# A change to a kernel

A Trainium2 kernel in Tile. Each change is traced through the code before it is run; then its result is given, and at the end why.

## The inputs

From the reference program:

~~~python
D_MODEL = 1024
BATCH = 1
SEQ = 256
DEPTH = 1
DEC_BATCH = 1
DEC_SEQ = 512
PAST_LEN = 128
RW = D_MODEL // 2
RN = 64
RH = RW // RN
DECAY_LORA = 64
AAA_LORA = 64
GATE_LORA = 160
GN_EPS = 64e-5
GW = D_MODEL - RW
GH = 4
GV = GW // GH
GK = GV // 2
GK_LORA = 16
GATE_NORM = 16.0
CHUNK = 64
GLA_EPS = 1e-5
R_COLS = 3 * RW + 2 * DECAY_LORA + 2 * AAA_LORA + GATE_LORA
G_COLS = 2 * GH * GK + GH * GV + GK_LORA + GH * GV
N_IN = R_COLS + G_COLS
N_MEM = 256
X_HEADS = 4
X_HD = D_MODEL // X_HEADS
D_FF = 4 * D_MODEL
NORM_EPS = 1e-6
kernel_name = 'hymba_rwkv7_gla_sandwich_encoder'
~~~

The reference program's inputs, by name, type and shape:

~~~text
x_prompt: float32 [1, 256, 1024]
x_sample: float32 [1, 512, 1024]
mem_prompt: float32 [1, 256, 1024]
mem_sample: float32 [1, 256, 1024]
g_mix_pre: float32 [1, 1024]
w_in: float32 [1, 1024, 3504]
mu_prev: float32 [1, 1952]
mu_next: float32 [1, 1952]
w0_f: float32 [1, 512]
w2_f: float32 [1, 64, 512]
w0_b: float32 [1, 512]
w2_b: float32 [1, 64, 512]
a0_f: float32 [1, 512]
a2_f: float32 [1, 64, 512]
a0_b: float32 [1, 512]
a2_b: float32 [1, 64, 512]
g2: float32 [1, 160, 512]
k_k: float32 [1, 512]
k_a: float32 [1, 512]
r_k: float32 [1, 8, 64]
lnx_w: float32 [1, 512]
lnx_b: float32 [1, 512]
gk2_f: float32 [1, 16, 256]
gkb_f: float32 [1, 256]
gk2_b: float32 [1, 16, 256]
gkb_b: float32 [1, 256]
gla_norm_w: float32 [1, 128]
w_out: float32 [1, 1024, 1024]
g_mix_post: float32 [1, 1024]
g_x_pre: float32 [1, 1024]
g_mem: float32 [1, 1024]
wq_x: float32 [1, 1024, 1024]
wkv_x: float32 [1, 1024, 2048]
wo_x: float32 [1, 1024, 1024]
g_x_post: float32 [1, 1024]
g_ffn_pre: float32 [1, 1024]
w_ff1: float32 [1, 1024, 4096]
w_ff2: float32 [1, 4096, 1024]
g_ffn_post: float32 [1, 1024]
~~~

## The kernel

This version passes the check below. Parts that the changes do not touch are left out, as marked.

~~~python
from contextlib import ExitStack
import concourse.bass as bass
import concourse.tile as tile
from concourse import mybir
from concourse.masks import make_identity
from concourse._compat import with_exitstack
F32 = mybir.dt.float32
F32R = mybir.dt.float32r
AF = mybir.ActivationFunctionType
ALU = mybir.AluOpType
PSUM = bass.MemoryType.PSUM
DRAM = bass.MemoryType.DRAM
PE = mybir.EngineType.PE
P = 128
D = 1024
KD = 8
T = 768
SEQS = ((0, 512), (512, 256))
NCH = 12
RW = 512
R_COLS = 1952
DFF = 4096
WBUFS = 3
X_SCALE = 256 ** -0.5
E_HALF = 0.6065306597126334
@with_exitstack
def kernel_body(ctx: ExitStack, tc: tile.TileContext, I, y_prompt, y_sample, stop=None, dbg=None):
# ... lines 28 to 30 left out
    pool = nc.gpsimd
    pe = nc.tensor
    dbg = dbg or {}
    def dma(out, in_):
        return nc.sync.dma_start(out=out, in_=in_)
    def order_after(ins, prev):
        if prev is not None:
            tc.add_manual_dep(
                ins.ins,
                prev.ins.name,
                mybir.DependencyInfo(mybir.DependencyClass.NoSync, mybir.DependencyReason.DATA),
                reason="psum group order",
            )
        return ins
    x_in = (I["x_sample"][0], I["x_prompt"][0])
    y_out = (y_sample[0], y_prompt[0])
    def x_rows(i):
        return x_in[0][i * P:(i + 1) * P, :] if i < 4 else x_in[1][(i - 4) * P:(i - 3) * P, :]
    def y_rows(i):
        return y_out[0][i * P:(i + 1) * P, :] if i < 4 else y_out[1][(i - 4) * P:(i - 3) * P, :]
    cp = ctx.enter_context(tc.tile_pool(name="cp", bufs=1))
    hp = ctx.enter_context(tc.tile_pool(name="hp", bufs=1))
    wp = ctx.enter_context(tc.tile_pool(name="wp", bufs=2))
    dp = ctx.enter_context(tc.tile_pool(name="dp", bufs=1, space=DRAM))
    ps = ctx.enter_context(tc.tile_pool(name="ps", bufs=1, space=PSUM))
    def psd(name):
        return ps.tile([P, 512], F32, tag="d", bufs=2, name=name)
    def psm(name):
        return ps.tile([P, 512], F32, tag="m", bufs=2, name=name)
    def psc(name):
        return ps.tile([P, 512], F32, tag="c", bufs=2, name=name)
    def psy(name):
        return ps.tile([P, 512], F32, tag="y", bufs=2, name=name)
    hT_hi = hp.tile([P, KD, T], F32R, tag="hh", name="hT_hi")
    hT_lo = hp.tile([P, KD, T], F32R, tag="hl", name="hT_lo")
    np1_cm = tc.tile_pool(name="np1", bufs=1)
    np1 = np1_cm.__enter__()
    xts = [np1.tile([P, D], F32, name=f"xt{i}") for i in range(6)]
    g_mix = np1.tile([P, D], F32, name="g_mix")
    for i, xt in enumerate(xts):
        dma(xt, x_rows(i))
        if i == 0:
            dma(g_mix, I["g_mix_pre"].broadcast_to([P, D]))
    ident = cp.tile([P, P], F32, name="ident")
    make_identity(nc, ident)
    ones_bd = cp.tile([P, P], F32, name="ones_bd")
# ... lines 77 to 79 left out
    ones_f = cp.tile([P, P], F32, name="ones_f")
    dve.memset(ones_f, 1.0)
    neg_half = cp.tile([P, 1], F32, name="neg_half")
    dve.memset(neg_half, -0.5)
    eps_kk = cp.tile([P, 1], F32, name="eps_kk")
    dve.memset(eps_kk, 1e-12)
    eps_gn = cp.tile([P, 1], F32, name="eps_gn")
    dve.memset(eps_gn, 64e-5)
    eps_gla = cp.tile([P, 1], F32, name="eps_gla")
    dve.memset(eps_gla, 1e-5)
    def tri_mask(name, cmp, step):
        m = cp.tile([P, 64], F32, name=name)
        pool.memset(m, 1.0)
        pool.affine_select(out=m[0:64, :], in_=m[0:64, :], compare_op=cmp, fill=0.0, base=0,
                           pattern=[[step, 64]], channel_multiplier=-step)
        dma(m[64:128, :], m[0:64, :])
        return m
    def bc(ap, n):
        return ap.unsqueeze(1).broadcast_to([ap.shape[0], n, ap.shape[1]])
    def fl(ap):
        return ap.rearrange("p a b -> p (a b)")
    def bl(ap, n):
        return ap.unsqueeze(2).broadcast_to([ap.shape[0], ap.shape[1], n])
    m_incl = (tri_mask("m_incl_f", ALU.is_ge, 1), tri_mask("m_incl_b", ALU.is_ge, -1))
    m_strict = (tri_mask("m_strict_f", ALU.is_gt, 1), tri_mask("m_strict_b", ALU.is_gt, -1))
    m_gla = cp.tile([P, 64], F32, name="m_gla")
    dma(m_gla[0:64, :], m_incl[0][0:64, :])
    dma(m_gla[64:128, :], m_incl[1][64:128, :])
    scan_mask = cp.tile([P, T], mybir.dt.bfloat16, name="scan_mask")
    dve.memset(scan_mask, 1.0)
    dve.memset(scan_mask[:, 0:T:64], 0.0)
    def split(hi, lo, src, lo_eng=None):
        act.activation(out=hi, in_=src, func=AF.Copy)
        (lo_eng or pool).tensor_tensor(out=lo, in0=src, in1=hi, op=ALU.subtract)
    nraw = [0]
    def load_split(src, hi, lo, lo_eng=None):
        for c0 in range(0, src.shape[-1], 512):
            cs = slice(c0, min(c0 + 512, src.shape[-1]))
            with tc.high_priority():
                raw = wp.tile([P, 512], F32, tag=("wr", "wh", "wl")[nraw[0] % 3], bufs=WBUFS, name="raw")[:, 0:cs.stop - c0]
                nraw[0] += 1
                dma(raw, src[:, cs])
                split(hi[:, cs], lo[:, cs], raw, lo_eng)
    def rstd_of(sp, src, eps, n, tag, junk=None):
        if junk is None:
            junk = sp.tile([P, n], F32, tag=tag + "j", bufs=1, name="junk")
        ss = sp.tile([P, 1], F32, tag=tag + "s", bufs=4, name="ss")
        act.activation(out=junk, in_=src, func=AF.Square, accum_out=ss)
        ms = sp.tile([P, 1], F32, tag=tag + "m", bufs=4, name="ms")
        pool.tensor_scalar(out=ms, in0=ss, scalar1=1.0 / n, scalar2=eps, op0=ALU.mult, op1=ALU.add)
        rs = sp.tile([P, 1], F32, tag=tag + "r", bufs=4, name="rs")
        pool.tensor_tensor(out=rs, in0=ms, in1=neg_half, op=ALU.pow)
        return rs
    def gain_row(sp, name, tag="grow"):
        g = sp.tile([P, D], F32, tag=tag, bufs=1, name="grow")
        dma(g, I[name].broadcast_to([P, D]))
        return g
    def pre_norm(sp, xt, tag, g, xn=None, junk=None):
        rs = rstd_of(sp, xt, 1e-6, D, tag, junk)
        if xn is None:
            xn = sp.tile([P, D], F32, tag=tag + "xn", bufs=2, name="xn")
        dve.scalar_tensor_tensor(out=xn, in0=xt, scalar=rs, in1=g, op0=ALU.mult, op1=ALU.mult)
        return xn
    def to_channels(xn, i, hi, lo, psf=psm):
        ts_ = slice(i * P, (i + 1) * P)
        for k0 in range(0, KD, 4):
            pt = psf("ptr")
            for k in range(4):
                pe.transpose(out=pt[:, k * P:(k + 1) * P], in_=xn[:, (k0 + k) * P:(k0 + k + 1) * P], identity=ident)
            pt = pt.rearrange("p (k x) -> p k x", k=4)
            act.activation(out=hi[:, k0:k0 + 4, ts_], in_=pt, func=AF.Copy)
            dve.tensor_tensor(out=lo[:, k0:k0 + 4, ts_], in0=pt, in1=hi[:, k0:k0 + 4, ts_], op=ALU.subtract)
    def load_block(parts, m, kd=KD, tag="w", kg=4, bufs=WBUFS, raw_bufs=WBUFS, pool_=None):
        sp = pool_ or wp
        res = []
        for k0 in range(0, kd, kg):
            with tc.high_priority():
                raw = sp.tile([P, kg, m], F32, tag=tag + "r", bufs=raw_bufs, name="wraw")
                for src, c0 in parts:
                    dma(raw[:, :, c0:c0 + src.shape[-1]], src[k0 * P:(k0 + kg) * P, :].rearrange("(k p) c -> p k c", p=P))
                hi = sp.tile([P, kg, m], F32R, tag=tag + "h", bufs=bufs, name="whi")
                lo = sp.tile([P, kg, m], F32R, tag=tag + "l", bufs=bufs, name="wlo")
                split(hi, lo, raw)
                res += [(hi[:, k, :], lo[:, k, :]) for k in range(kg)]
        return res
    def mm3(out, pairs):
        n = 3 * len(pairs)
        i = 0
        for (ah, al), (bh, bl) in pairs:
            for a, b in ((ah, bh), (ah, bl), (al, bh)):
                pe.matmul(out=out, lhsT=a, rhs=b, start=(i == 0), stop=(i == n - 1))
                i += 1
    def channels_product(w, m, hi, lo, seqs=SEQS, wc0=0):
        res = []
        for c0, n in seqs:
            pd = psd("pd")
            mm3(pd[0:m, 0:n], [((wh[:, wc0:wc0 + m], wl[:, wc0:wc0 + m]),
                                (hi[:, k, c0:c0 + n], lo[:, k, c0:c0 + n])) for k, (wh, wl) in enumerate(w)])
            res.append((c0, n, pd))
        return res
    for i, xt in enumerate(xts):
        to_channels(pre_norm(np1, xt, "n", g_mix), i, hT_hi, hT_lo)
    cv = cp.tile([P, P], F32, name="cv")
    mu0 = cp.tile([P, 16], F32, name="mu0")
    ka1 = cp.tile([P, 4], F32, name="ka1")
    rows = np1.tile([P, P], F32, name="rows")
# ... lines 186 to 188 left out
    def vec_rows(name, src, n):
        col[name] = nrow[0]
        dma(rows[nrow[0]:nrow[0] + n, :], src.rearrange("(b p) -> b p", p=P))
        nrow[0] += n
# ... lines 193 to 197 left out
        vec_rows(v, I[v][0], 4)
    vec_rows("r_k", I["r_k"][0].rearrange("h d -> (h d)"), 4)
    col["gkb"] = nrow[0]
    dma(rows[nrow[0]:nrow[0] + 4, 0:64], I["gkb_f"][0].rearrange("(h d) -> h d", d=64))
    dma(rows[nrow[0]:nrow[0] + 4, 64:128], I["gkb_b"][0].rearrange("(h d) -> h d", d=64))
    nrow[0] += 4
    vec_rows("gla_norm_w", I["gla_norm_w"][0], 1)
    assert nrow[0] <= P
    t = psm("cvp")
    pe.transpose(out=t[:, 0:P], in_=rows, identity=ident)
    dve.tensor_copy(out=cv, in_=t[:, 0:P])
    def cvc(name, i=0):
        return cv[:, col[name] + i:col[name] + i + 1]
    dve.tensor_tensor(out=mu0, in0=cv[:, col["mu_prev"]:col["mu_prev"] + 16],
                      in1=cv[:, col["mu_next"]:col["mu_next"] + 16], op=ALU.add)
    dve.tensor_scalar(out=mu0, in0=mu0, scalar1=-1.0, scalar2=1.0, op0=ALU.mult, op1=ALU.add)
    dve.tensor_scalar(out=ka1, in0=cv[:, col["k_a"]:col["k_a"] + 4], scalar1=-1.0, scalar2=1.0,
                      op0=ALU.mult, op1=ALU.add)
    np1_cm.__exit__(None, None, None)
    if "hT_hi" in dbg:
        dma(dbg["hT_hi"], hT_hi.bitcast(F32))
        dma(dbg["hT_lo"], hT_lo.bitcast(F32))
    if stop == "norm":
        return
    w_in = I["w_in"][0]
    lora = dp.tile([4, 5, P, T], F32, name="lora")
    gz = dp.tile([4, P, T], F32, name="gz")
    def w_cols(c0, n):
        return w_in[:, c0:c0 + n]
    def shift_evac(res, mu, dst, m=P):
        for c0, n, pd in res:
          with tc.high_priority():
            act.activation(out=dst(c0, n), in_=pd[0:m, 0:n], func=AF.Copy, scale=mu0[0:m, mu:mu + 1])
            o = dst(c0 + 1, n - 1)
            dve.scalar_tensor_tensor(out=o, in0=pd[0:m, 0:n - 1], scalar=cvc("mu_prev", mu)[0:m, :],
                                     in1=o, op0=ALU.mult, op1=ALU.add)
            o = dst(c0, n - 1)
            dve.scalar_tensor_tensor(out=o, in0=pd[0:m, 1:n], scalar=cvc("mu_next", mu)[0:m, :],
                                     in1=o, op0=ALU.mult, op1=ALU.add)
    with tc.tile_pool(name="lp", bufs=1) as lp:
        w2s = lp.tile([P, RW], F32, name="w2s")
        a2s = lp.tile([P, RW], F32, name="a2s")
        g2a = lp.tile([P, RW], F32, name="g2a")
        g2b = lp.tile([32, RW], F32, name="g2b")
        gk2s = lp.tile([48, 4, P], F32, name="gk2s")
        dma(w2s[0:64, :], I["w2_f"][0])
        dma(w2s[64:128, :], I["w2_b"][0])
        dma(a2s[0:64, :], I["a2_f"][0])
        dma(a2s[64:128, :], I["a2_b"][0])
        dma(g2a, I["g2"][0][0:128, :])
        dma(g2b, I["g2"][0][128:160, :])
        dma(gk2s[32:48, :, 0:64], I["gk2_f"][0].rearrange("r (h d) -> r h d", d=64))
        dma(gk2s[32:48, :, 64:128], I["gk2_b"][0].rearrange("r (h d) -> r h d", d=64))
        small = []
        for i, parts in enumerate((
            [(w_cols(1536, 128), 0)],
            [(w_cols(1664, 128), 0)],
            [(w_cols(1792, 128), 0)],
            [(w_cols(1920, 32), 0), (w_cols(2976, 16), 32)],
        )):
            m = 48 if i == 3 else P
            w = load_block(parts, m)
            st = lp.tile([m, T], F32, name=f"small{i}")
            shift_evac(channels_product(w, m, hT_hi, hT_lo), 12 + i,
                       lambda c0, n: st[:, c0:c0 + n], m)
            small.append(st)
        act.activation(out=small[0], in_=small[0], func=AF.Tanh)
        act.activation(out=small[2], in_=small[2], func=AF.Sigmoid)
        act.activation(out=small[3][0:32, :], in_=small[3][0:32, :], func=AF.Sigmoid)
        for p in range(4):
            cs = slice(p * P, (p + 1) * P)
            for kind in (0, 2):
                ots = [lp.tile([P, T], F32, tag="lo", bufs=6, name="lo_t") for _ in range(2)]
                wt, xt = (w2s, small[0]) if kind < 2 else (a2s, small[1])
                for c0, n in SEQS:
                    pts = [psm("lops"), psc("lops")]
                    for d, hs in enumerate((slice(0, 64), slice(64, 128))):
                        pe.matmul(out=pts[d][:, 0:n], lhsT=wt[hs, cs], rhs=xt[hs, c0:c0 + n], start=True, stop=True)
                    for d in range(2):
                        act.activation(out=ots[d][:, c0:c0 + n], in_=pts[d][:, 0:n], func=AF.Sigmoid,
                                       bias=cvc(("w0_f", "w0_b", "a0_f", "a0_b")[kind + d], p))
                for d in range(2):
                    dma(lora[p, kind + d], ots[d])
            ots = [lp.tile([P, T], F32, tag="lo", bufs=6, name="lo_t") for _ in range(2)]
            for c0, n in SEQS:
                pt, pz = psy("lops"), psd("gzps")
                pe.matmul(out=pt[:, 0:n], lhsT=g2a[:, cs], rhs=small[2][:, c0:c0 + n], start=True, stop=False)
                pe.matmul(out=pt[:, 0:n], lhsT=g2b[:, cs], rhs=small[3][0:32, c0:c0 + n], start=False, stop=True)
                pe.matmul(out=pz[:, 0:n], lhsT=gk2s[32:48, p, :], rhs=small[3][32:48, c0:c0 + n], start=True, stop=True)
                dve.tensor_copy(out=ots[0][:, c0:c0 + n], in_=pt[:, 0:n])
                dve.tensor_scalar(out=ots[1][:, c0:c0 + n], in0=pz[:, 0:n], scalar1=cvc("gkb", p), scalar2=None, op0=ALU.add)
            dma(lora[p, 4], ots[0])
            dma(gz[p], ots[1])
    if "lora" in dbg:
        dma(dbg["lora"], lora)
        dma(dbg["gz"], gz)
    if stop == "lora":
        return
    tc.keep_in_program_order(act.preload_act_table_set("natural_log_exp_and_others"))
    mixd = dp.tile([KD, P, T], F32, name="mixd")
    bond = dp.tile([4, P, T], F32, name="bond")
    ld = [dp.tile([32, 4, NCH, 32], F32, name=f"ld{d}") for d in range(2)]
    qd = [dp.tile([32, 4, NCH, 32], F32, name=f"qd{d}") for d in range(2)]
    td = [dp.tile([32, 4, NCH, 32], F32, name=f"td{d}") for d in range(2)]
    def slot(d, c):
        first, n = (0, 8) if c < 8 else (8, 4)
        i = (c - first) if d == 0 else (first + n - 1 - c)
        if i < 4:
            return 4 * i + (0 if c < 8 else 2) + d
        return 16 + 2 * (i - 4) + d
    def runs(chunks, d):
        out = []
        for c in chunks:
            s_ = slot(d, c)
            if out and out[-1][0] + len(out[-1][1]) == c and (
                    len(out[-1][1]) < 2 or s_ - out[-1][1][-1] == out[-1][1][1] - out[-1][1][0]):
                out[-1][1].append(s_)
            else:
                out.append((c, [s_]))
        res = []
        for c, sl in out:
            st = sl[1] - sl[0] if len(sl) > 1 else 1
            end = sl[-1] + (1 if st > 0 else -1)
            res.append((c, len(sl), slice(sl[0], None if end < 0 else end, st)))
        return res
    gqk = dp.tile([4, P, T], F32, name="gqk")
    ggd = dp.tile([4, P, T], F32, name="ggd")
    gvd = dp.tile([T, 512], F32, name="gvd")
    kvk = dp.tile([KD, P, 512], F32, name="kvk")
    kvv = dp.tile([4, P, D], F32, name="kvv")
    mems = (I["mem_sample"][0], I["mem_prompt"][0])
    wkv = I["wkv_x"][0]
    rkvd = dp.tile([2, 3, P, T], F32, name="rkvd")
    with tc.tile_pool(name="mp", bufs=1) as mp:
        ar, bkt, rbk, tts, tdz, px = [], [], [], [], [], []
        for d in range(2):
            ar.append(mp.tile([P, NCH, 3, 64], F32, name=f"ar{d}"))
            bkt.append(mp.tile([P, NCH, 2, 64], F32, name=f"bkt{d}"))
            rbk.append(mp.tile([P, NCH, P], F32, name=f"rbk{d}"))
            for i in range(2):
                t = mp.tile([P, NCH, 64], F32, name=f"tt{i}{d}")
                pool.memset(t, 0.0)
                tts.append(t)
            t = mp.tile([P, NCH, 32], F32, name=f"tdz{d}")
            pool.memset(t, 0.0)
            tdz.append(t)
            t = mp.tile([P, NCH, 65], F32, name=f"px{d}")
            pool.memset(t, 1.0)
            px.append(t)
        xv = mp.tile([P, 24, 2, 64], F32, name="xv")
        snf = mp.tile([P, 32, 32], F32, name="snf")
        sn = snf[0:112]
        sqf = mp.tile([P, 32, 32], F32, name="sqf")
        sq = sqf[0:112]
        sxf = mp.tile([P, 32, 32], F32, name="sxf")
        sx = sxf[0:112]
        stmp = mp.tile([112, 256], F32, name="stmp")
        pool.memset(sn, 0.0)
        def pt_(tag, shape=None, bufs=1):
            return mp.tile(shape or [P, T], F32, tag=tag, bufs=bufs, name=tag)
        def v3(ap, lo=0, hi=P):
            return ap[lo:hi, :].rearrange("p (c t) -> p c t", t=64)
        HS = (slice(0, 64), slice(64, 128))
        def rkv_block(p, i, dst):
            c0, mu = ((512, 4), (0, 0), (1024, 8))[i]
            w = load_block([(w_cols(c0 + p * P, P), 0)], P)
            shift_evac(channels_product(w, P, hT_hi, hT_lo), mu + p, dst)
        def rkv_early(p, i):
            ot = pt_("gd")
            rkv_block(p, i, lambda c, n: ot[:, c:c + n])
            dma(rkvd[p - 2, i], ot)
        def rkv(p):
            r_, k_ = pt_("r"), pt_("k")
            v_ = pt_("v", [P, T + 128])
            pool.memset(v_[:, 0:64], 0.0)
            pool.memset(v_[:, T + 64:T + 128], 0.0)
            for i, (t_, o) in enumerate(((k_, 0), (r_, 0), (v_, 64))):
                if p < 2:
                    rkv_block(p, i, lambda c, n: t_[:, o + c:o + c + n])
                else:
                    dma(t_[:, o:o + T], rkvd[p - 2, i])
            return dict(p=p, r=r_, k=k_, v=v_)
        def head_sums(src, fn):
            for c0, n in SEQS:
                pt = psm("hsum")
                pe.matmul(out=pt[:, 0:n], lhsT=ones_bd, rhs=src[:, c0:c0 + n], start=True, stop=True)
                fn(c0, n, pt)
        def decays(st, d):
# ... lines 386 to 405 left out
        def bk_of(pinv, nka, kd):
            b_ = mp.tile([P, NCH, 2, 64], F32, tag="bk", bufs=2, name="bk")
            dve.tensor_tensor(out=b_[0:64, :, 0, :], in0=v3(nka, 0, 64), in1=v3(pinv, 0, 64), op=ALU.mult)
            pool.tensor_tensor(out=b_[64:128, :, 1, :], in0=v3(nka, 64), in1=v3(pinv, 64), op=ALU.mult)
            dve.tensor_tensor(out=b_[0:64, :, 1, :], in0=v3(kd, 0, 64), in1=v3(pinv, 0, 64), op=ALU.mult)
            pool.tensor_tensor(out=b_[64:128, :, 0, :], in0=v3(kd, 64), in1=v3(pinv, 64), op=ALU.mult)
            return b_
        def lower(st, d):
            kkp, b_ = pt_("wa"), st["bk"][d]
            dve.tensor_tensor(out=v3(kkp), in0=v3(st["kk"]), in1=px[d][:, :, d:64 + d], op=ALU.mult)
            lt = mp.tile([P, NCH, 64], F32, tag="lsb", bufs=2, name="lsb")
            for c0, n in ((0, 8), (8, 4)):
                pm = psm("low").rearrange("p (c x) -> p c x", x=64)
                for c in range(n):
                    for h, hs in enumerate(HS):
                        pe.matmul(out=pm[hs, c, :], lhsT=b_[hs, c0 + c, h, :], rhs=v3(kkp, hs.start, hs.stop)[:, c0 + c, :],
                                  start=True, stop=True)
                act.activation(out=lt[:, c0:c0 + n, :], in_=pm[:, 0:n, :], func=AF.Copy)
            for j in range(4):
                dma(ld[d][:, j], lt[j * 32:(j + 1) * 32, :, (j % 2) * 32:(j % 2) * 32 + 32])
            st["lts"].append(lt)
        def prep(st):
            p = st["p"]
            kk, wa = pt_("kk"), pt_("wa")
            act.activation(out=wa, in_=st["k"], func=AF.Square, scale=cvc("k_k", p))
            dve.tensor_scalar(out=kk, in0=st["k"], scalar1=cvc("k_k", p), scalar2=None, op0=ALU.mult)
            head_sums(wa, lambda c0, n, pt: act.activation(out=wa[:, c0:c0 + n], in_=pt[:, 0:n], func=AF.Ln, bias=eps_kk))
            act.activation(out=wa, in_=wa, func=AF.Exp, scale=-0.5)
# ... lines 434 to 437 left out
            pcs = st["pcs"] = mp.tile([P, 24], F32, tag="pcs", bufs=2, name="pcs")
            for d in range(2):
# ... lines 440 to 444 left out
                for c, n, sl in runs(range(NCH), d):
                    pool.tensor_scalar(out=pcs[:, sl], in0=px[d][:, c:c + n, 64 if d == 0 else 0], scalar1=1.0, scalar2=None,
                                       op0=ALU.mult)
        def bonus(st):
            p, kds = st["p"], st["kds"]
            dve.scalar_tensor_tensor(out=kds, in0=kds, scalar=cvc("r_k", p), in1=st["r"], op0=ALU.mult, op1=ALU.mult)
            head_sums(kds, lambda c0, n, pt: dve.tensor_tensor(
                out=kds[:, c0:c0 + n], in0=pt[:, 0:n], in1=st["v"][:, 64 + c0:64 + c0 + n], op=ALU.mult))
            dma(bond[p], kds)
        GROUPS = ((0, 0), (1, 4), (0, 8), (1, 8), (0, 4), (1, 0))
        def ar_group(st, d, c):
            cs = slice(c, c + 4)
            ts_ = slice(c * 64, c * 64 + 256)
            kk, r_, a_ = st["kk"][:, ts_], st["r"][:, ts_], ar[d]
            dve.tensor_tensor(out=a_[0:64, cs, 0, :], in0=v3(kk, 0, 64), in1=px[d][0:64, cs, d:64 + d], op=ALU.mult)
            pool.tensor_tensor(out=a_[64:128, cs, 2, :], in0=v3(kk, 64), in1=px[d][64:128, cs, d:64 + d], op=ALU.mult)
            pool.tensor_tensor(out=a_[:, cs, 1, :], in0=v3(r_), in1=px[d][:, cs, 1 - d:65 - d], op=ALU.mult)
        def scores(b_, d, c):
            a_, cs = ar[d], slice(c, c + 4)
            sa = psc("sca").rearrange("p (u x) -> p u x", u=4)
            sb = psc("scb").rearrange("p (u x) -> p u x", u=4)
            for u in range(4):
                pe.matmul(out=sa[:, u, :], lhsT=fl(b_[0:64, c + u]), rhs=fl(a_[0:64, c + u, 0:2, :]),
                          start=True, stop=True)
                pe.matmul(out=sb[:, u, :], lhsT=fl(b_[64:128, c + u]), rhs=fl(a_[64:128, c + u, 1:3, :]),
                          start=True, stop=True)
            dve.tensor_tensor(out=a_[64:128, cs, 0, :], in0=sa[64:128, :, 0:64], in1=bc(m_strict[d][64:128, :], 4), op=ALU.mult)
            dve.tensor_tensor(out=rbk[d][:, cs, 0:64], in0=sa[:, :, 64:128], in1=bc(m_incl[d], 4), op=ALU.mult)
            dve.tensor_tensor(out=a_[0:64, cs, 2, :], in0=sb[0:64, :, 64:128], in1=bc(m_strict[d][0:64, :], 4), op=ALU.mult)
            dve.tensor_tensor(out=rbk[d][:, cs, 64:128], in0=sb[:, :, 0:64], in1=bc(m_incl[d], 4), op=ALU.mult)
            for h in range(2):
                pt = psc("bktp")[:, 0:256].rearrange("p (c x) -> p c x", c=4)
                for u in range(4):
                    pe.transpose(out=pt[:, u, :], in_=fl(b_[HS[h], c + u]), identity=ident[HS[h], HS[h]])
                act.activation(out=bkt[d][:, cs, h, :], in_=pt, func=AF.Copy)
        def inverses(st):
            flat = fl
            tt = st["tt"] = tts[st["p"] % 2::2]
            dma(sn[0:48], ld[0].rearrange("s b c t -> (b c) s t"))
# ... lines 484 to 500 left out
            for d in range(2):
                for j in range(4):
                    rs = slice(j * 32, j * 32 + 32)
                    dma(tt[d][rs, :, (j % 2) * 32:(j % 2) * 32 + 32], qd[d][:, j])
                    if j % 2 == d:
                        dma(tdz[d][rs], td[d][:, j])
        def join(st):
            tt, lts = st["tt"], st["lts"]
            fts = []
            for d in range(2):
                o1 = 32 - 32 * d
                pm = psc("merge1")[:, 0:NCH * 32].rearrange("p (c x) -> p c x", x=32)
                for c in range(NCH):
                    for hs in HS:
                        pe.matmul(out=pm[hs, c, :], lhsT=lts[d][hs, c, :], rhs=tdz[d][hs, c, :], start=True, stop=True)
                ft = sqf[:, 12 * d:12 * d + 12, :]
                for h in (0, 64):
                    act.activation(out=ft[h + o1:h + o1 + 32], in_=pm[h + o1:h + o1 + 32], func=AF.Copy)
                fts.append(ft)
            for d in range(2):
                o0, o1 = 32 * d, 32 - 32 * d
                pn = psc("merge2")[:, 0:NCH * 32].rearrange("p (c x) -> p c x", x=32)
                for c in range(NCH):
                    for h in (0, 64):
                        ks_ = slice(h + o1, h + o1 + 32)
                        pe.matmul(out=pn[h + o0:h + o0 + 32, c, :], lhsT=fts[d][ks_, c, :], rhs=tt[d][ks_, c, o1:o1 + 32],
                                  start=True, stop=True)
                for h in (0, 64):
                    dve.tensor_copy(out=tt[d][h + o0:h + o0 + 32, :, o1:o1 + 32], in_=pn[h + o0:h + o0 + 32])
        def products(st):
# ... lines 531 to 537 left out
            for w0 in range(0, 13, 4):
                nw = min(4, 13 - w0)
                pv = psc("pv").rearrange("p (w x) -> p w x", x=P)
                for w in range(w0, w0 + nw):
                    pe.transpose(out=pv[:, w - w0, :], in_=v_[:, w * 64:w * 64 + 128], identity=ident)
                for d in range(2):
                    for c, n, sl in runs([w for w in range(w0, w0 + nw) if w < NCH], d):
# ... lines 545 to 547 left out
        def recurrence(st):
            pcs, tt = st["pcs"], st["tt"]
            yb = st["yb"] = (psy("ys"), psy("yp"))
            last = [None, None]
            count = [0, 0]
            total = (2 * (8 * 2 * 2 - 2), 2 * (4 * 2 * 2 - 2))
            def ymm(seq, **kw):
                ins = pe.matmul(start=(count[seq] < 2), stop=(count[seq] >= total[seq] - 2), **kw)
                last[seq] = order_after(ins, last[seq])
                count[seq] += 1
            def evac(h, out, in_):
                if h == 0:
                    act.activation(out=out, in_=in_, func=AF.Copy)
                else:
                    dve.tensor_copy(out=out, in_=in_)
            for i in range(8):
# ... lines 564 to 567 left out
                rh = mp.tile([P, 4, 64], F32, tag="rh", bufs=1, name="rh")
                for h, hs in enumerate(HS):
                    pr = psc("rhs").rearrange("p (u x) -> p u x", x=64)
                    for u, (s_, d, c) in enumerate(units):
                        pe.matmul(out=pr[hs, u, :], lhsT=ar[d][:, c, 2 * h, :], rhs=xv[:, base + u, h, :], start=True, stop=True)
                    evac(h, rh[hs, 0:nu], pr[hs, 0:nu])
                sp_ = mp.tile([P, 4, 64], F32, tag="sp", bufs=1, name="sp")
                if i > 0:
                    for u, (s_, d, c) in enumerate(units):
                        for h, hs in enumerate(HS):
                            ymm(s_, out=yb[s_][hs, (c - 8 * s_) * 64:(c - 8 * s_) * 64 + 64], lhsT=xv[hs, base + u, h, :],
                                rhs=ar[d][hs, c, 1, :])
                    if nn:
                        for h, hs in enumerate(HS):
                            pool.tensor_tensor(out=sp_[hs, 0:nn], in0=xv[hs, base:base + nn, h, :],
                                               in1=bl(pcs[hs, base:base + nn], 64), op=ALU.mult)
                for h, hs in enumerate(HS):
                    pu = psc("u").rearrange("p (u x) -> p u x", x=64)
                    for u, (s_, d, c) in enumerate(units):
                        pe.matmul(out=pu[hs, u, :], lhsT=tt[d][hs, c, :], rhs=rh[hs, u, :], start=True, stop=True)
                    evac(h, xv[hs, base:base + nu, h, :], pu[hs, 0:nu])
                if nn:
                    pss = psc("s").rearrange("p (u x) -> p u x", x=64)
                    for u, (s_, d, c) in enumerate(units[0:nn]):
                        for h, hs in enumerate(HS):
                            pe.matmul(out=pss[hs, u, :], lhsT=bkt[d][:, c, h, :], rhs=xv[:, base + u, h, :],
                                      start=True, stop=True)
                    t1 = mp.tile([P, 4, 64], F32, tag="rh", bufs=1, name="t1")
                    dve.tensor_tensor(out=t1[:, 0:nn], in0=pss[:, 0:nn], in1=bl(pcs[:, base:base + nn], 64), op=ALU.mult)
                    for h, (hs, eng) in enumerate(zip(HS, (dve, pool))):
                        to = xv[hs, nb:nb + nn, h, :]
                        if i > 0:
                            eng.tensor_tensor(out=to, in0=t1[hs, 0:nn], in1=sp_[hs, 0:nn], op=ALU.add)
                        else:
                            eng.tensor_scalar(out=to, in0=t1[hs, 0:nn], scalar1=1.0, scalar2=None, op0=ALU.mult)
                for u, (s_, d, c) in enumerate(units):
                    for h in range(2):
                        ymm(s_, out=yb[s_][HS[h], (c - 8 * s_) * 64:(c - 8 * s_) * 64 + 64],
                            lhsT=xv[:, base + u, h, :], rhs=rbk[d][:, c, h * 64:h * 64 + 64])
        def finish(st):
            p, yb = st["p"], st["yb"]
            pa, pb = pt_("wc"), pt_("wb")
            for s_, (c0, n) in enumerate(SEQS):
                act.activation(out=pa[:, c0:c0 + n], in_=yb[s_][:, 0:n], func=AF.Copy)
            head_sums(pa, lambda c0, n, pt: dve.scalar_tensor_tensor(
# ... lines 613 to 626 left out
        def gla_dense(g, i):
# ... lines 628 to 630 left out
            for c, n, pd in channels_product(w, P, hT_hi, hT_lo):
                with tc.high_priority():
                    act.activation(out=ot[:, c:c + n], in_=pd[:, 0:n], func=AF.Copy)
            if g < 3:
# ... lines 635 to 637 left out
            for c, n in SEQS:
                pt = psd("gvt")
                for j in range(0, n, P):
                    pe.transpose(out=pt[:, j:j + P], in_=ot[:, c + j:c + j + P], identity=ident)
                with tc.high_priority():
                    dve.tensor_copy(out=vt[:, c:c + n], in_=pt[:, 0:n])
            dma(gvd.rearrange("(j p) e -> p j e", p=P)[:, :, i * P:(i + 1) * P], vt.rearrange("p (j e) -> p j e", e=P))
        def gla_head(h, slot_):
            odd = h % 2
            qs, ks, z = slot_(0), slot_(14 if odd else 1), slot_(15 if odd else 2)
            hr = slice((h % 2) * 64, (h % 2) * 64 + 64)
            for half in (slice(0, 64), slice(64, 128)):
                dma(qs[half], gqk[h // 2, hr])
                dma(ks[half], gqk[2 + h // 2, hr])
# ... lines 652 to 654 left out
            vd = slot_(8, 2).rearrange("p (c e) -> p c e", e=P)
            for half in (slice(0, 64), slice(64, 128)):
                dma(vd[half], gvd.rearrange("(c s) e -> s c e", s=64)[:, :, h * P:(h + 1) * P])
            e1, b16 = slot_(3), slot_(4)
# ... lines 659 to 670 left out
            dec = mp.tile([P, NCH], F32, tag="dec", bufs=2, name="dec")
            pool.tensor_scalar(out=dec[0:64], in0=g3(eb[0:64])[:, :, 63], scalar1=1.0, scalar2=None, op0=ALU.mult)
            pool.tensor_scalar(out=dec[64:128], in0=g3(eb[64:128])[:, :, 0], scalar1=1.0, scalar2=None, op0=ALU.mult)
            dve.tensor_tensor(out=ks, in0=ks, in1=ei, op=ALU.mult)
            dve.scalar_tensor_tensor(out=qs, in0=qs, scalar=0.125, in1=eb, op0=ALU.mult, op1=ALU.mult)
# ... lines 676 to 678 left out
            for c0, n in SEQS:
                pf, pb_ = psd("gsf"), psd("gsb")
                for c in range(0, n, 64):
                    cc = slice(c0 + c, c0 + c + 64)
                    pe.matmul(out=pf[0:64, c:c + 64], lhsT=ks[0:64, cc], rhs=qs[0:64, cc], start=True, stop=True)
                    pe.matmul(out=pb_[64:128, c:c + 64], lhsT=ks[64:128, cc], rhs=qs[64:128, cc], start=True, stop=True)
                dve.tensor_tensor(out=g3(at[0:64, c0:c0 + n]), in0=g3(pf[0:64, 0:n]), in1=bc(m_gla[0:64], n // 64), op=ALU.mult)
                dve.tensor_tensor(out=g3(at[64:128, c0:c0 + n]), in0=g3(pb_[64:128, 0:n]), in1=bc(m_gla[64:128], n // 64),
                                  op=ALU.mult)
            kt = slot_(5).rearrange("p (c e) -> p c e", e=P)
            for c0, n in SEQS:
                pt = psd("gkt")
                for j in range(0, n, P):
                    pe.transpose(out=pt[:, j:j + P], in_=kdec[:, c0 + j:c0 + j + P], identity=ident)
                act.activation(out=kt[:, c0 // P:(c0 + n) // P, :], in_=pt[:, 0:n].rearrange("p (j x) -> p j x", x=P), func=AF.Copy)
            sg = slot_(10, 2).rearrange("p (c e) -> p c e", e=P)
            pds = {}
            for c0 in range(0, NCH, 4):
                for par in range(2):
                    pt = psd("gds").rearrange("p (c e) -> p c e", e=P)
                    for c in (c0 + par, c0 + par + 2):
                        rs = slice(par * 64, par * 64 + 64)
                        pe.matmul(out=pt[:, (c - c0) // 2, :], lhsT=kt[rs, c // 2, :], rhs=vn[rs, c // 2, :], start=True, stop=True)
                        pds[c] = pt[:, (c - c0) // 2, :]
                    act.activation(out=sg[:, c0 + par:c0 + 4:2, :], in_=pt[:, 0:2, :], func=AF.Copy)
# ... lines 704 to 715 left out
            for c0, n in SEQS:
                po = psd("go")
                prev = None
                for c in range(0, n, 64):
                    cc = (c0 + c) // 64
                    tk = slice(c0 + c, c0 + c + 64)
                    prev = order_after(pe.matmul(out=po[:, c:c + 64], lhsT=st[:, cc, :], rhs=qs[:, tk],
                                                 start=(c == 0), stop=False), prev)
                    prev = order_after(pe.matmul(out=po[:, c:c + 64], lhsT=vd[:, cc, :], rhs=at[:, tk],
                                                 start=False, stop=(c == n - 64)), prev)
                act.activation(out=oa[:, c0:c0 + n], in_=po[:, 0:n], func=AF.Copy)
            act.activation(out=ob, in_=oa, func=AF.Square)
            for c0, n in SEQS:
                pt = psd("gsum")
                pe.matmul(out=pt[:, 0:n], lhsT=ones_f, rhs=ob[:, c0:c0 + n], start=True, stop=True)
                act.activation(out=ob[:, c0:c0 + n], in_=pt[:, 0:n], func=AF.Ln, bias=eps_gla, scale=1.0 / 128)
            act.activation(out=ob, in_=ob, func=AF.Exp, scale=-0.5)
# ... lines 733 to 742 left out
        def memory_blocks():
            mh = hp.tile([P, KD, 512], F32R, tag="hh", name="mem_hi")
            ml = hp.tile([P, KD, 512], F32R, tag="hl", name="mem_lo")
            g, *xts = (fl(t) for t in (sxf, snf, sqf))
            junk = mp.tile([P, D], F32, tag="bk", bufs=2, name="junk")
            dma(g, I["g_mem"].broadcast_to([P, D]))
            for i in range(4):
                xt = xts[i % 2]
                dma(xt, mems[i // 2][(i % 2) * P:(i % 2) * P + P, :])
                pre_norm(mp, xt, "mn", g, xt, junk)
                to_channels(xt, i, mh, ml, psd)
            for b in range(16):
                w = load_block([(wkv[:, b * P:(b + 1) * P], 0)], P)
                (_, _, pd), = channels_product(w, P, mh, ml, seqs=((0, 512),))
                if b >= KD:
                    ot = pt_("gd")
                    with tc.high_priority():
                        act.activation(out=ot[:, 0:512], in_=pd, func=AF.Copy)
                    pd = psd("kvt")
                    for j in range(4):
                        pe.transpose(out=pd[:, j * P:(j + 1) * P], in_=ot[:, j * P:(j + 1) * P], identity=ident)
                ot = pt_("r")[:, 0:512]
                with tc.high_priority():
                    act.activation(out=ot, in_=pd, func=AF.Copy)
                if b < KD:
# ... lines 768 to 775 left out
        def ahead(p):
            st = rkv(p)
            with tc.high_priority(offset=2000):
                prep(st)
                bonus(st)
                inverses(st)
            return st
        st, prev = ahead(0), None
        for f, i, j in early.pop(0):
            f(i, j)
        for p in range(npair):
            cur = st
            with tc.high_priority(offset=4000):
                products(cur)
                join(cur)
# ... lines 791 to 797 left out
            elif p == 2:
                ga = hp.tile([P, 8 * T], F32, tag="hh", name="gla_a")
                gb = hp.tile([P, 8 * T], F32, tag="hl", name="gla_b")
                for h in range(4):
                    gla_head(h, lambda i, n=1: (ga if i < 8 else gb)[:, (i % 8) * T:(i % 8 + n) * T])
            else:
                memory_blocks()
            with tc.high_priority(offset=4000):
                recurrence(cur)
            prev = cur
# ... lines 808 to 817 left out
    x1d = dp.tile([T, D], F32, name="x1d")
    x2d = dp.tile([T, D], F32, name="x2d")
    def load_half(sp, w, c0, kd=KD, kg=2, bufs=4):
        return load_block([(w[:, c0:c0 + 512], 0)], 512, kd=kd, tag="W", kg=kg, bufs=bufs, raw_bufs=2, pool_=sp)
    def tokens_product(w, hi, lo, i, kd=KD):
        pd = psd("pd")
        ts_ = slice(i * P, (i + 1) * P)
        mm3(pd, [((hi[:, k, ts_], lo[:, k, ts_]), w[k]) for k in range(kd)])
        return pd
    def post_norm(sp, mo, g, res, out):
        rs = rstd_of(sp, mo, 1e-6, D, "pn")
        dve.scalar_tensor_tensor(out=mo, in0=mo, scalar=rs, in1=g, op0=ALU.mult, op1=ALU.mult)
        dve.tensor_tensor(out=out, in0=mo, in1=res, op=ALU.add)
    def load_rows(sp, w, ks):
        res = {}
        for k in ks:
            hi = sp.tile([P, D], F32R, name=f"W_hi{k}")
            lo = sp.tile([P, D], F32R, name=f"W_lo{k}")
            load_split(w[k * P:(k + 1) * P, :], hi, lo)
            res[k] = (hi, lo)
        return res
    def out_projection(sp, wt, h, res_rows, g_post, xd, g_pre):
        g, gp = gain_row(sp, g_post), gain_row(sp, g_pre, "gpre")
        hh = hp.tile([P, KD, T], F32R, tag="hh", name="hT_hi")
        hl = hp.tile([P, KD, T], F32R, tag="hl", name="hT_lo")
        for i in range(6):
            ts_ = slice(i * P, (i + 1) * P)
            res = sp.tile([P, D], F32, tag="res", bufs=2, name="res")
            dma(res, res_rows(i))
            mo = sp.tile([P, D], F32, tag="mo", bufs=2, name="mo")
            ss = sp.tile([P, 2], F32, tag="ss2", bufs=2, name="ss2")
            pds = []
            for half in range(2):
                cs = slice(half * 512, half * 512 + 512)
                pd = (psd, psy)[i % 2]("po")
                mm3(pd, [((h[k][0][:, ts_], h[k][1][:, ts_]), (wt[k][0][:, cs], wt[k][1][:, cs])) for k in wt])
                with tc.high_priority():
                    act.activation(out=mo[:, cs], in_=pd, func=AF.Square, scale=1.0 / 32, accum_out=ss[:, half:half + 1])
                pds.append((pd, cs))
            with tc.high_priority():
                ms = sp.tile([P, 1], F32, tag="ms2", bufs=2, name="ms2")
                pool.tensor_scalar(out=ms, in0=ss[:, 0:1], scalar1=ss[:, 1:2], scalar2=1e-6, op0=ALU.add, op1=ALU.add)
                rs = sp.tile([P, 1], F32, tag="rs2", bufs=2, name="rs2")
                pool.tensor_tensor(out=rs, in0=ms, in1=neg_half, op=ALU.pow)
                for pd, cs in pds:
                    dve.scalar_tensor_tensor(out=mo[:, cs], in0=pd, scalar=rs, in1=g[:, cs], op0=ALU.mult, op1=ALU.mult)
                dve.tensor_tensor(out=res, in0=mo, in1=res, op=ALU.add)
                dma(xd[ts_, :], res)
                to_channels(pre_norm(sp, res, "pn", gp, mo, mo), i, hh, hl, (psm, psc)[i % 2])
        return hh, hl
    with tc.tile_pool(name="op1", bufs=1) as op1:
        order = (4, 5, 6, 7, 0, 1, 2, 3)
        mix = {}
        for k in order:
            mix[k] = tuple(op1.tile([P, T], F32R, name=f"mix_{n}{k}") for n in ("hi", "lo"))
            load_split(mixd[k], *mix[k], lo_eng=dve)
        hT_hi, hT_lo = out_projection(op1, load_rows(op1, I["w_out"][0], order), mix, x_rows, "g_mix_post", x1d,
                                      "g_x_pre")
# ... lines 876 to 880 left out
    with tc.tile_pool(name="ao", bufs=1) as ao:
        oh = ao.tile([P, KD, T], F32R, name="oh")
        ol = ao.tile([P, KD, T], F32R, name="ol")
        ap_cm = tc.tile_pool(name="ap", bufs=2)
        ap = ap_cm.__enter__()
        def queries(h):
            qh = ap.tile([P, 2, T], F32R, tag="qh", name="qh")
            ql = ap.tile([P, 2, T], F32R, tag="ql", name="ql")
            for b in range(2):
                w = load_block([(wq[:, (2 * h + b) * P:(2 * h + b + 1) * P], 0)], P)
                for c0, n, pd in channels_product(w, P, hT_hi, hT_lo):
                    with tc.high_priority():
                        act.activation(out=qh[:, b, c0:c0 + n], in_=pd[:, 0:n], func=AF.Copy)
                        dve.tensor_tensor(out=ql[:, b, c0:c0 + n], in0=pd[:, 0:n], in1=qh[:, b, c0:c0 + n], op=ALU.subtract)
            return qh, ql
        ahead_q = queries(0)
        wo = load_rows(ao, I["wo_x"][0], range(3))
        for h in range(4):
            (kh, kl), (vh, vl) = [[ap.tile([P] + sh, F32R, tag=t + x, bufs=1, name=t + x) for x in "hl"]
                                  for t, sh in (("k", [2, 512]), ("v", [4, 256]))]
            for i in range(4):
                raw = ap.tile([P, 512], F32, tag="kvr", bufs=2, name="kvr")
# ... lines 903 to 913 left out
            for s_, (c0, n) in enumerate(SEQS):
                ms = slice(s_ * 256, s_ * 256 + 256)
                pts = []
                for i in range(c0 // P, (c0 + n) // P):
# ... lines 918 to 920 left out
                    mx = ap.tile([P, 1], F32, tag="mx", bufs=4, name="mx")
                    dve.tensor_reduce(out=mx, in_=pm[:, 0:256], axis=mybir.AxisListType.X, op=ALU.max)
                    nm = ap.tile([P, 1], F32, tag="nm", bufs=4, name="nm")
                    pool.tensor_scalar(out=nm, in0=mx, scalar1=-X_SCALE, scalar2=None, op0=ALU.mult)
                    pr = ap.tile([P, 256], F32, tag="pr", bufs=6, name="pr")
                    sm = ap.tile([P, 1], F32, tag="sm", bufs=4, name="sm")
                    act.activation(out=pr, in_=pm[:, 0:256], func=AF.Exp, scale=X_SCALE, bias=nm, accum_out=sm)
                    rc = ap.tile([P, 1], F32, tag="rc", bufs=4, name="rc")
# ... lines 929 to 931 left out
                th = ap.tile([P, 2, 512], F32R, tag="th", bufs=1, name="th")
                tl = ap.tile([P, 2, 512], F32R, tag="tl", bufs=1, name="tl")
# ... lines 934 to 948 left out
        with tc.tile_pool(name="op2", bufs=1) as op2:
# ... lines 950 to 956 left out
    with tc.tile_pool(name="fp", bufs=1) as fp:
        acc = fp.tile([P, 6, D], F32, name="acc")
        g = gain_row(fp, "g_ffn_post")
        for f in range(8):
            uh = fp.tile([P, 4, T], F32R, tag="uh", bufs=2, name="uh")
            ul = fp.tile([P, 4, T], F32R, tag="ul", bufs=2, name="ul")
            for b in range(4):
                w = load_block([(I["w_ff1"][0][:, (4 * f + b) * P:(4 * f + b + 1) * P], 0)], P)
                for c0, n, pd in channels_product(w, P, hT_hi, hT_lo):
                    rl = fp.tile([P, 512], F32, tag="rl", bufs=2, name="rl")
# ... lines 967 to 971 left out
            for half, i in ((h, i) for h in range(2) for i in range(6)) if f < 7 else ((h, i) for i in range(6) for h in range(2)):
                if f == 7 and not half:
                    res = fp.tile([P, D], F32, tag="res", bufs=2, name="res")
# ... lines 975 to 984 left out
_INS = [
# ... lines 986 to 990 left out
_OUTS = [(1, 256, 1024), (1, 512, 1024)]
def kernel(**inputs):
# ... lines 993 to 997 left out
    for name in _INS:
        a = np.ascontiguousarray(inputs[name])
        arrays[f"in_{name}_dram"] = a
        aps[name] = nc.dram_tensor(f"in_{name}_dram", a.shape, mybir.dt.from_np(a.dtype), kind="ExternalInput").ap()
    outs = [nc.dram_tensor(f"out_{i}_dram", shape, F32, kind="ExternalOutput").ap() for i, shape in enumerate(_OUTS)]
# ... lines 1003 to 1007 left out
~~~

## The check

Each version is built for the chip and then run in the instruction-level simulator with its race detector on. The run must end, and the outputs must be finite and agree with the reference within bounds. A version can fail by a data race, a semaphore race, a deadlock, NaN or inf, wrong values, a read of memory that it has not written, or a refusal by the build. The simulator fills memory that was never written with NaN and refuses most reads of bytes that still belong to an earlier tile. Tile gives a tile its slot at its first write; tiles of one tag take their slots in the order in which the code first writes them, while other ready work may be reordered; a deadlock over slots is found when the kernel is built. The race detector takes semaphore waits and drains, with what follows from them, as order. Queue order serves between TensorE's matmuls and transposes, except in the row-tile case below; on another engine it does not order a compute instruction's write after an earlier compute instruction's read, whatever the distance. It also counts as data races, when nothing orders them, two engines on one PSUM bank and 32-partition quadrant, reads included; two matmuls from different row tiles of one tiling mode into one bank and quadrant; and two Pool instructions in which different Q7 cores both read or both write the same 16 partitions, the cores being counted from each operand's start partition. A wait on an engine's compute instruction covers its earlier compute instructions. Most reads of SBUF or PSUM bytes last written under another tensor's name are refused, padding included.

## Change 1, to the kernel above

~~~diff
--- before.py
+++ after.py
@@ -240,6 +240,7 @@
         g2a = lp.tile([P, RW], F32, name="g2a")
         g2b = lp.tile([32, RW], F32, name="g2b")
         gk2s = lp.tile([48, 4, P], F32, name="gk2s")
+        pool.memset(gk2s, 0.0)
         dma(w2s[0:64, :], I["w2_f"][0])
         dma(w2s[64:128, :], I["w2_b"][0])
         dma(a2s[0:64, :], I["a2_f"][0])
@@ -248,6 +249,14 @@
         dma(g2b, I["g2"][0][128:160, :])
         dma(gk2s[32:48, :, 0:64], I["gk2_f"][0].rearrange("r (h d) -> r h d", d=64))
         dma(gk2s[32:48, :, 64:128], I["gk2_b"][0].rearrange("r (h d) -> r h d", d=64))
+        def halves(t, lo_eng=None):
+            hi = lp.tile(list(t.shape), F32R, name="lp_hi")
+            lo = lp.tile(list(t.shape), F32R, name="lp_lo")
+            with tc.high_priority():
+                split(hi, lo, t, lo_eng)
+            return hi, lo
+        w2s, a2s, g2a, g2b = (halves(t) for t in (w2s, a2s, g2a, g2b))
+        gk2s = [t.rearrange("r (h d) -> r h d", d=P) for t in halves(fl(gk2s))]
         small = []
         for i, parts in enumerate((
             [(w_cols(1536, 128), 0)],
@@ -264,6 +273,7 @@
         act.activation(out=small[0], in_=small[0], func=AF.Tanh)
         act.activation(out=small[2], in_=small[2], func=AF.Sigmoid)
         act.activation(out=small[3][0:32, :], in_=small[3][0:32, :], func=AF.Sigmoid)
+        small = [halves(t, dve) for t in small]
         for p in range(4):
             cs = slice(p * P, (p + 1) * P)
             for kind in (0, 2):
@@ -272,7 +282,7 @@
                 for c0, n in SEQS:
                     pts = [psm("lops"), psc("lops")]
                     for d, hs in enumerate((slice(0, 64), slice(64, 128))):
-                        pe.matmul(out=pts[d][:, 0:n], lhsT=wt[hs, cs], rhs=xt[hs, c0:c0 + n], start=True, stop=True)
+                        mm3(pts[d][:, 0:n], [([w[hs, cs] for w in wt], [x[hs, c0:c0 + n] for x in xt])])
                     for d in range(2):
                         act.activation(out=ots[d][:, c0:c0 + n], in_=pts[d][:, 0:n], func=AF.Sigmoid,
                                        bias=cvc(("w0_f", "w0_b", "a0_f", "a0_b")[kind + d], p))
@@ -281,9 +291,10 @@
             ots = [lp.tile([P, T], F32, tag="lo", bufs=6, name="lo_t") for _ in range(2)]
             for c0, n in SEQS:
                 pt, pz = psy("lops"), psd("gzps")
-                pe.matmul(out=pt[:, 0:n], lhsT=g2a[:, cs], rhs=small[2][:, c0:c0 + n], start=True, stop=False)
-                pe.matmul(out=pt[:, 0:n], lhsT=g2b[:, cs], rhs=small[3][0:32, c0:c0 + n], start=False, stop=True)
-                pe.matmul(out=pz[:, 0:n], lhsT=gk2s[32:48, p, :], rhs=small[3][32:48, c0:c0 + n], start=True, stop=True)
+                tk = slice(c0, c0 + n)
+                mm3(pt[:, 0:n], [([w[:, cs] for w in g2a], [x[:, tk] for x in small[2]]),
+                                 ([w[:, cs] for w in g2b], [x[0:32, tk] for x in small[3]])])
+                mm3(pz[:, 0:n], [([w[32:48, p, :] for w in gk2s], [x[32:48, tk] for x in small[3]])])
                 dve.tensor_copy(out=ots[0][:, c0:c0 + n], in_=pt[:, 0:n])
                 dve.tensor_scalar(out=ots[1][:, c0:c0 + n], in0=pz[:, 0:n], scalar1=cvc("gkb", p), scalar2=None, op0=ALU.add)
             dma(lora[p, 4], ots[0])
~~~

### Trace

1. The hunks in order.
 - Hunk 1 adds `pool.memset(gk2s, 0.0)` on the [48, 4, 128] tile, before the DMAs into its rows 32:48.
 - Hunk 2 adds `halves`, which makes two F32R tiles in pool `lp` (bufs=1) named "lp_hi" and "lp_lo", with no tag, and fills them with `split`. It is called for w2s, a2s, g2a, g2b and `fl(gk2s)`.
 - Hunk 3 calls `halves(t, dve)` on the four `small` tiles after the activations.
 - Hunk 4 turns the w2/a2 matmul into three through `mm3`, into `pts[d]` (tags m and c).
 - Hunk 5 does the same for g2 (six matmuls, tag y) and gk2 (three, tag d).

2. Memset of gk2s. Does it leave a hole or an unordered write? `fl(gk2s)` is split over all 48 rows, and the DMAs fill only rows 32:48, so rows 0:32 need a writer. The memset supplies it under the same tile name. The DMAs overlap it in rows 32:48, and Tile tracks write after write. Pool writing SBUF from partition 0 is legal. Closed.

3. Operands of `split`. `hi` is written by ScalarE from an SBUF F32 source. `lo` is src minus hi, on Pool for the weights and on VectorE for the smalls, all in SBUF. Both inputs start at partition 0, so no quadrant mismatch arises. `list(t.shape)` gives [128, 512] for w2s, a2s and g2a, [32, 512] for g2b, [48, 512] for the flattened gk2s, and [128, 768] or [48, 768] for the smalls. The rearrange with d=128 restores [48, 4, 128]. Four results unpack into four names. Every element of each source has a writer: w2s and a2s by two DMAs each, g2a and g2b by one each, small3 by the 48-row evacuation. Closed.

4. Shapes in `mm3`. For w2, p=0, d=1: lhsT is rows 64:128, columns 0:128, and rhs is rows 64:128, columns c0:c0+n, so K=64 on both sides. Each pair is a two-element list, which `(ah, al), (bh, bl)` unpacks. For g2, i runs 0 to 5: start at 0, stop at 5, with three matmuls of K=128 and then three of K=32 at row 0. For gk2, rows 32:48 are used on both sides. At n=512 the output is 512 fp32, one 2 KiB bank, as the Trainium skill's PSUM page allows.

5. PSUM rows and banks. Can d=0 (rows 0:64) and d=1 (rows 64:128) hit one bank? `pts = [psm("lops"), psc("lops")]` keeps them on different tags, so on different banks. Inside one group all three matmuls use one row tile. The g2 group mixes a full-height product with a K=32 one, which are not two row tiles of one tiling mode. TensorE order then serves. Closed.

6. Slots of the new tiles. Which tag do "lp_hi" and "lp_lo" take? The call has no `tag=`. In the printed code `tri_mask` uses the variable `m` with `name=name` in `cp`, bufs=1, and four such masks stay live together. `load_rows` uses variable `hi` with `name=f"W_hi{k}"`, and eight stay live. The variable therefore does not decide when a name is given; the name does. Distinct names give distinct slots. `halves` uses one constant name for every call, so all nine `hi` tiles share tag "lp_hi", and all nine `lo` tiles share "lp_lo". The pool has bufs=1, so each tag has one slot.

7. First trip. `halves(w2s)` writes lp_hi number 1, which takes the only slot. Its readers are the Pool subtraction and the matmuls `w[hs, cs] for w in wt` with kind 0, for p=0 up to p=3. The slot is released only after all of those. 
 Second trip: `halves(a2s)` needs lp_hi number 2, whose first write waits for that release.

8. Can number 1 be released without number 2? Its first matmul, p=0, kind=0, c0=0, reads `xt = small[0]`, now the pair made by `halves(small[0], dve)`. That pair is lp_hi number 6 (after w2s, a2s, g2a, g2b, gk2s). Tiles of one tag are first written in code order, so number 6 comes after numbers 2 to 5. Number 2 waits for number 1's release, number 1's release waits for its matmuls, and those wait for number 6. This is a cycle.

9. Could reordering or high priority break it? `with tc.high_priority()` moves ready work forward, but the first write of number 2 is not ready while the slot is held. Other work, such as the `small` projections, can go on into lp's own tiles `small0` to `small3`, but that does not release number 1. The middle case is no better: number 4 (g2b) would be held until p=3, which needs number 9 (small3). The last tile, number 9, is itself needed at p=0. At least nine slots per tag would be needed at once. The shared slot is sized to the largest member, 768 × 4 = 3072 bytes per partition, so each of the two new tags asks for only 3 KiB and a space refusal is not what meets this first.

10. Other tags touched by the diff. "lo" stays at bufs=6, with two tiles per output as before, and the PSUM tags keep two slots, each released by the following evacuation. Nothing else new waits. `load_block` still uses explicit tags in `wp` and has no relation to `lp`.

11. Weighing. Steps 2 to 5 close: coverage, engines, shapes and banks hold. The one fault is the constant name in a bufs=1 pool whose nine tiles must be live together. It holds on every schedule, and a slot cycle is found when the kernel is built, before any value or race can be seen. The remaining doubt is only whether a repeated explicit name gets its own slot. The naming in the passing code and the rule that the default tag follows the name speak against that. The forecast is a deadlock over the slots of "lp_hi", reported by the build.

Verdict before the run: it deadlocks (chance of passing: 4 in 100).

### Result

The version deadlocked.

~~~text
DeadlockException: Deadlock detected!
Tile gla_b_5279 (needed by I-5368, InstMemset from kernel.py::717) is waiting for a slot of tag 'hl' of pool 'hp' (bufs=1); all of that tag's slots are held by hT_lo_70.
Tile lp_hi_318 (needed by I-320, InstActivation from kernel.py::112) is waiting for a slot of tag 'lp_hi' (without tag= or offset=, a tile's tag is its name) of pool 'lp' (bufs=1); all of that tag's slots are held by lp_hi_314.
Tile whi_1071 (needed by I-1073, InstActivation from kernel.py::112) is waiting for a slot of tag 'wh' of pool 'wp' (bufs=3); all of that tag's slots are held by whi_1003, whi_1065, whi_997.
Tile wraw_1421 (needed by I-1422, InstDMACopy from kernel.py::35) is waiting for a slot of tag 'wr' of pool 'wp' (bufs=3); all of that tag's slots are held by wraw_1069, wraw_1131, wraw_1137.
If the tiles on a line above must be live at the same time, raise bufs= for their tag or give some of them another tag.
  line 1014, in kernel: with tile.TileContext(nc, schedule_with_timeline_sim=True) as tc:
~~~

## Trying a fix

Steps 6 to 8 found it: lp_hi_314 is the w2s half holding the only "lp_hi" slot (bufs=1), lp_hi_318 the waiting a2s half. The gla_b, whi and wraw lines follow from the stall. Nine slots per tag are needed; "lp_lo" shares the slip.

~~~diff
--- before.py
+++ after.py
@@ -251,6 +251,6 @@
         dma(gk2s[32:48, :, 64:128], I["gk2_b"][0].rearrange("r (h d) -> r h d", d=64))
         def halves(t, lo_eng=None):
-            hi = lp.tile(list(t.shape), F32R, name="lp_hi")
-            lo = lp.tile(list(t.shape), F32R, name="lp_lo")
+            hi = lp.tile(list(t.shape), F32R, tag="lp_hi", bufs=9, name="lp_hi")
+            lo = lp.tile(list(t.shape), F32R, tag="lp_lo", bufs=9, name="lp_lo")
             with tc.high_priority():
                 split(hi, lo, t, lo_eng)
~~~

Five weights and four smalls fill nine slots per tag, so no half waits for another. Two tags of nine 3 KiB slots take 54 KiB; with about 40 KiB already in lp that is 94 KiB, below the roughly 130 KiB of printed tiles that mp holds after lp closes. The remaining risk is a fault hidden by the deadlock, such as F32R matmuls on partial rows; the operand shapes and PSUM banks give no sign of one. Chance of passing: 87 in 100.

The patched version passed the check.

The patched version passed in the simulator but was not run on a chip. The run confirms that nine slots per tag end the deadlock and that the build has room for them; it does not check the forecast's space totals one by one. The patch cures the fault, adds no order and keeps all five hunks. It gives up some space: each slot is 3 KiB, though the weight halves need 2 KiB.

## Why change 1 failed

A tile's tag, where neither `tag=` nor `offset=` is given, is its name, as the message itself states; tiles of one tag are first written in code order. A group of tiles that must be live together therefore needs as many slots. Before the change the same matmuls read `w2s`, `a2s`, `g2a`, `g2b`, `gk2s` and the `small{i}` tiles directly, each under its own name and so in its own slot.

On a chip. The build stops while the instructions are being ordered, so no program exists and nothing reaches a chip.

The trace in hindsight. Steps 6 to 8 decided it. The recount agrees: 5 + 4 = 9 tiles, the `small[0]` pair sixth, the largest 768 × 4 = 3072 bytes. Step 10 goes too far in "Nothing else new waits": the message lists three further waits, on 'hl' of `hp` and on 'wh' and 'wr' of `wp`, and the pass shows that they needed no mending of their own. The result settles step 11's doubt: a repeated explicit name does not get its own slot. The patched version's pass supports the closings of steps 2 to 5 under this check. Nothing decisive rested on left-out lines.

To carry over. When a helper called several times creates tiles with a constant `name=` and no `tag=`, count how many of its results must be live together. If they outnumber the tag's `bufs`, give them names or tags of their own, or raise the `bufs` of the shared tag.
